# Low-part operands of the split-precision attention score products: full-height key remainders in both blocks, their storage, counts, and the SBUF space that pays for them

A Trainium2 kernel in raw Bass, reviewed for correctness before it was run.

## The reference

~~~python
import math
import jax, jax.numpy as jnp
from jax import lax
import numpy as np
D_MODEL = 1024
BATCH = 1
SEQ = 512
DEPTH = 1
CHUNK = 64
Q_BLOCK = 128
PLE_DIM = 256
D_MIX = D_MODEL
D_ATTN = D_MIX // 2
D_CONV = D_MIX - D_ATTN
N_HEADS_A = 4
HEAD_DIM_V = D_ATTN // N_HEADS_A
HEAD_DIM_QK = HEAD_DIM_V // 2
CONV_WIDTH = 3
N_IN_PARTS = 8
D_IN = 4 * D_ATTN + 4 * D_CONV
EPS = 1e-6
SUBLN_EPS = 1e-5
def rms_norm(x, gain, eps=EPS):
    xf = x.astype(jnp.float32)
    y = xf * lax.rsqrt(jnp.mean(xf * xf, axis=-1, keepdims=True) + eps)
    return (y * gain.astype(jnp.float32)).astype(x.dtype)
def alibi_slopes(n_heads):
    return jnp.exp2(-8.0 * jnp.arange(1, n_heads + 1, dtype=jnp.float32) / n_heads)
def diff_attention(q, k, v, lam, slopes):
    seq = q.shape[1]
    scale = HEAD_DIM_QK ** -0.5
    outs = []
    for q0 in range(0, seq, Q_BLOCK):
        k_end = q0 + Q_BLOCK
        t = jnp.arange(q0, k_end)
        s = jnp.arange(k_end)
        scores = jnp.einsum('bqhmd,bkhmd->bhmqk', q[:, q0:k_end], k[:, :k_end]).astype(jnp.float32) * scale
        dist = jnp.abs(t[:, None] - s[None, :]).astype(jnp.float32)
        allowed = (s[None, :] // CHUNK) <= (t[:, None] // CHUNK)
        bias = jnp.where(allowed[None], -slopes[:, None, None] * dist[None], -jnp.inf)
        probs = jax.nn.softmax(scores + bias[None, :, None], axis=-1)
        weights = probs[:, :, 0] - lam * probs[:, :, 1]
        outs.append(jnp.einsum('bhqk,bkhd->bqhd', weights.astype(v.dtype), v[:, :k_end]))
    return jnp.concatenate(outs, axis=1)
def first_inputs(seed: int = 0) -> dict:
    key = jax.random.key(seed)
    ks = jax.random.split(key, 16)
    f32 = jnp.float32
    x = jax.random.normal(ks[0], (BATCH, SEQ, D_MODEL), f32)
    p = jax.random.normal(ks[1], (DEPTH, BATCH, SEQ, PLE_DIM), f32)
    pre_norm_gain = 1.0 + 0.02 * jax.random.normal(ks[2], (DEPTH, D_MODEL), f32)
    w_in = jax.random.normal(ks[3], (DEPTH, D_MODEL, D_IN), f32) * D_MODEL ** -0.5
    lambda_q1 = 0.1 * jax.random.normal(ks[4], (DEPTH, HEAD_DIM_QK), f32)
    lambda_k1 = 0.1 * jax.random.normal(ks[5], (DEPTH, HEAD_DIM_QK), f32)
    lambda_q2 = 0.1 * jax.random.normal(ks[6], (DEPTH, HEAD_DIM_QK), f32)
    lambda_k2 = 0.1 * jax.random.normal(ks[7], (DEPTH, HEAD_DIM_QK), f32)
    subln_gain = 1.0 + 0.02 * jax.random.normal(ks[8], (DEPTH, HEAD_DIM_V), f32)
    conv_w = jax.random.normal(ks[9], (DEPTH, CONV_WIDTH, D_CONV), f32) * CONV_WIDTH ** -0.5
    w_out = jax.random.normal(ks[10], (DEPTH, D_MIX, D_MODEL), f32) * D_MIX ** -0.5
    post_norm_gain = 1.0 + 0.02 * jax.random.normal(ks[11], (DEPTH, D_MODEL), f32)
    w_ple_proj = jax.random.normal(ks[12], (DEPTH, PLE_DIM, D_MODEL), f32) * PLE_DIM ** -0.5
    ple_norm_gain = 1.0 + 0.02 * jax.random.normal(ks[13], (DEPTH, D_MODEL), f32)
    w_ple_gate = jax.random.normal(ks[14], (DEPTH, D_MODEL, D_MODEL), f32) * D_MODEL ** -0.5
    return {"x": x, "p": p, "pre_norm_gain": pre_norm_gain, "w_in": w_in,
            "lambda_q1": lambda_q1, "lambda_k1": lambda_k1, "lambda_q2": lambda_q2,
            "lambda_k2": lambda_k2, "subln_gain": subln_gain, "conv_w": conv_w,
            "w_out": w_out, "post_norm_gain": post_norm_gain, "w_ple_proj": w_ple_proj,
            "ple_norm_gain": ple_norm_gain, "w_ple_gate": w_ple_gate}
def first_block(x, p, pre_norm_gain, w_in, lambda_q1, lambda_k1, lambda_q2, lambda_k2,
              subln_gain, conv_w, w_out, post_norm_gain, w_ple_proj, ple_norm_gain, w_ple_gate):
    bsz, seq, _ = x.shape
    slopes = alibi_slopes(N_HEADS_A)
    for i in range(DEPTH):
        lambda_init = 0.8 - 0.6 * math.exp(-0.3 * i)
        h = rms_norm(x, pre_norm_gain[i])
        proj = h @ w_in[i]
        q, k, v, z_a, b_gate, c_gate, u, z_c = jnp.split(proj, N_IN_PARTS, axis=-1)
        q = q.reshape(bsz, seq, N_HEADS_A, 2, HEAD_DIM_QK)
        k = k.reshape(bsz, seq, N_HEADS_A, 2, HEAD_DIM_QK)
        v = v.reshape(bsz, seq, N_HEADS_A, HEAD_DIM_V)
        lam = (jnp.exp(jnp.sum((lambda_q1[i] * lambda_k1[i]).astype(jnp.float32)))
               - jnp.exp(jnp.sum((lambda_q2[i] * lambda_k2[i]).astype(jnp.float32)))
               + lambda_init)
        attn = diff_attention(q, k, v, lam, slopes)
        attn = rms_norm(attn, subln_gain[i], SUBLN_EPS) * (1.0 - lambda_init)
        attn = attn.reshape(bsz, seq, D_ATTN) * jax.nn.silu(z_a)
        g = c_gate * u
        g_pad = jnp.pad(g, ((0, 0), (CONV_WIDTH - 1, 0), (0, 0)))
        conv = conv_w[i, 0] * g_pad[:, 0:seq]
        for j in range(1, CONV_WIDTH):
            conv = conv + conv_w[i, j] * g_pad[:, j:j + seq]
        conv_out = b_gate * conv * jax.nn.silu(z_c)
        mixed = jnp.concatenate([attn, conv_out], axis=-1) @ w_out[i]
        x = x + rms_norm(mixed, post_norm_gain[i])
        e = rms_norm(p[i] @ w_ple_proj[i], ple_norm_gain[i])
        x = x + jax.nn.sigmoid(x @ w_ple_gate[i]) * e
    return x
DEPTH_2 = 2
N_A_LAYERS = DEPTH_2 // 2
N_B_LAYERS = DEPTH_2 - N_A_LAYERS
CHUNK_2 = 128
A_WIDTH = 2 * D_MODEL
A_GROUPS = 8
A_GROUP_CH = A_WIDTH // A_GROUPS
HEAD_DIM = 64
N_Q_HEADS = D_MODEL // HEAD_DIM
N_KV_HEADS = 4
Q_PER_KV = N_Q_HEADS // N_KV_HEADS
B_WIDTH = N_Q_HEADS * HEAD_DIM
KV_WIDTH = N_KV_HEADS * HEAD_DIM
WINDOW = 128
BLOCK = 128
def rms_norm_2(x, g):
    xf = x.astype(jnp.float32)
    y = xf * lax.rsqrt(jnp.mean(xf * xf, axis=-1, keepdims=True) + EPS)
    return (y * g.astype(jnp.float32)).astype(x.dtype)
def layer_norm(x, g, b):
    xf = x.astype(jnp.float32)
    mu = jnp.mean(xf, axis=-1, keepdims=True)
    var = jnp.mean(jnp.square(xf - mu), axis=-1, keepdims=True)
    y = (xf - mu) * lax.rsqrt(var + EPS)
    return (y * g.astype(jnp.float32) + b.astype(jnp.float32)).astype(x.dtype)
def alibi_slopes_2(n_heads):
    return jnp.asarray(np.array([2.0 ** (-8.0 * (h + 1) / n_heads) for h in range(n_heads)], dtype=np.float32))
def gmlp_mixer(h, w_in, ln_g, ln_b, w_s, b_s, w_out):
    bsz, s_len, _ = h.shape
    u, v, z = jnp.split(h @ w_in, 3, axis=-1)
    u = jax.nn.gelu(u)
    v = layer_norm(jax.nn.gelu(v), ln_g, ln_b)
    n_chunks = s_len // CHUNK_2
    v = v.reshape(bsz, n_chunks, CHUNK_2, A_GROUPS, A_GROUP_CH)
    causal = jnp.tril(jnp.ones((CHUNK_2, CHUNK_2), dtype=bool))
    w_causal = jnp.where(causal[None], w_s, 0.0).astype(v.dtype)
    s = jnp.einsum('gts,bnsgc->bntgc', w_causal, v) + b_s.T[:, :, None].astype(v.dtype)
    s = s.reshape(bsz, s_len, A_WIDTH)
    y = u * s * jax.nn.silu(z)
    return y @ w_out
def swa_mixer(h, k, v, w_in, sinks, w_out):
    bsz, s_len, _ = h.shape
    q, z = jnp.split(h @ w_in, 2, axis=-1)
    q = q * (HEAD_DIM ** -0.5)
    n_blocks = s_len // BLOCK
    q_blocks = q.reshape(bsz, n_blocks, BLOCK, N_KV_HEADS, Q_PER_KV, HEAD_DIM).transpose(1, 0, 2, 3, 4, 5)
    pad = jnp.zeros((bsz, BLOCK, N_KV_HEADS, HEAD_DIM), k.dtype)
    k_pad = jnp.concatenate([pad, k], axis=1)
    v_pad = jnp.concatenate([pad, v], axis=1)
    r = jnp.arange(BLOCK)[:, None]
    c = jnp.arange(2 * BLOCK)[None, :]
    dist = BLOCK + r - c
    in_window = (dist >= 0) & (dist < WINDOW)
    slopes = alibi_slopes_2(N_Q_HEADS).reshape(N_KV_HEADS, Q_PER_KV)
    alibi = -slopes[:, :, None, None] * dist.astype(jnp.float32)
    sink = sinks.astype(jnp.float32).reshape(N_KV_HEADS, Q_PER_KV)[None, :, :, None]
    def block_fn(args):
        i, qb = args
        start = i * BLOCK
        kb = lax.dynamic_slice_in_dim(k_pad, start, 2 * BLOCK, axis=1)
        vb = lax.dynamic_slice_in_dim(v_pad, start, 2 * BLOCK, axis=1)
        logits = jnp.einsum('btkgd,bskd->bkgts', qb, kb).astype(jnp.float32) + alibi
        valid = in_window & ((start - BLOCK + c) >= 0)
        logits = jnp.where(valid, logits, -jnp.inf)
        m = jnp.maximum(jnp.max(logits, axis=-1), sink)
        p = jnp.exp(logits - m[..., None])
        denom = jnp.sum(p, axis=-1) + jnp.exp(sink - m)
        o = jnp.einsum('bkgts,bskd->btkgd', p.astype(vb.dtype), vb).astype(jnp.float32)
        o = o / denom.transpose(0, 3, 1, 2)[..., None]
        return o.astype(h.dtype)
    out = lax.map(block_fn, (jnp.arange(n_blocks), q_blocks))
    out = out.transpose(1, 0, 2, 3, 4, 5).reshape(bsz, s_len, B_WIDTH)
    y = out * jax.nn.silu(z)
    return y @ w_out
def second_inputs(seed: int = 0) -> dict:
    key = jax.random.key(seed)
    ks = jax.random.split(key, 20)
    f32 = jnp.float32
    nrm = lambda k, shape, scale: jax.random.normal(k, shape, f32) * scale
    x = jax.random.normal(ks[0], (BATCH, SEQ, D_MODEL), f32)
    a_w_in = nrm(ks[1], (N_A_LAYERS, D_MODEL, 3 * A_WIDTH), D_MODEL ** -0.5)
    a_ln_g = 1.0 + nrm(ks[2], (N_A_LAYERS, A_WIDTH), 0.05)
    a_ln_b = nrm(ks[3], (N_A_LAYERS, A_WIDTH), 0.02)
    a_w_s = nrm(ks[4], (N_A_LAYERS, A_GROUPS, CHUNK_2, CHUNK_2), CHUNK_2 ** -0.5)
    a_b_s = 1.0 + nrm(ks[5], (N_A_LAYERS, A_GROUPS, CHUNK_2), 0.1)
    a_w_out = nrm(ks[6], (N_A_LAYERS, A_WIDTH, D_MODEL), A_WIDTH ** -0.5)
    a_pre_g = 1.0 + nrm(ks[7], (N_A_LAYERS, D_MODEL), 0.05)
    a_post_g = 1.0 + nrm(ks[8], (N_A_LAYERS, D_MODEL), 0.05)
    kv_norm_g = 1.0 + nrm(ks[9], (D_MODEL,), 0.05)
    w_k = nrm(ks[10], (D_MODEL, KV_WIDTH), D_MODEL ** -0.5)
    w_v = nrm(ks[11], (D_MODEL, KV_WIDTH), D_MODEL ** -0.5)
    b_w_in = nrm(ks[12], (N_B_LAYERS, D_MODEL, 2 * B_WIDTH), D_MODEL ** -0.5)
    b_sinks = nrm(ks[13], (N_B_LAYERS, N_Q_HEADS), 0.5)
    b_w_out = nrm(ks[14], (N_B_LAYERS, B_WIDTH, D_MODEL), B_WIDTH ** -0.5)
    b_pre_g = 1.0 + nrm(ks[15], (N_B_LAYERS, D_MODEL), 0.05)
    b_post_g = 1.0 + nrm(ks[16], (N_B_LAYERS, D_MODEL), 0.05)
    return {"x": x, "a_w_in": a_w_in, "a_ln_g": a_ln_g, "a_ln_b": a_ln_b, "a_w_s": a_w_s,
            "a_b_s": a_b_s, "a_w_out": a_w_out, "a_pre_g": a_pre_g, "a_post_g": a_post_g,
            "kv_norm_g": kv_norm_g, "w_k": w_k, "w_v": w_v, "b_w_in": b_w_in, "b_sinks": b_sinks,
            "b_w_out": b_w_out, "b_pre_g": b_pre_g, "b_post_g": b_post_g}
def second_block(x, a_w_in, a_ln_g, a_ln_b, a_w_s, a_b_s, a_w_out, a_pre_g, a_post_g,
              kv_norm_g, w_k, w_v, b_w_in, b_sinks, b_w_out, b_pre_g, b_post_g):
    bsz, s_len, _ = x.shape
    h = x
    k_shared = None
    v_shared = None
    for layer in range(DEPTH_2):
        if layer < N_A_LAYERS:
            i = layer
            y = gmlp_mixer(rms_norm_2(h, a_pre_g[i]), a_w_in[i], a_ln_g[i], a_ln_b[i],
                           a_w_s[i], a_b_s[i], a_w_out[i])
            h = h + rms_norm_2(y, a_post_g[i])
            if layer == N_A_LAYERS - 1:
                kv_in = rms_norm_2(h, kv_norm_g)
                k_shared = (kv_in @ w_k).reshape(bsz, s_len, N_KV_HEADS, HEAD_DIM)
                v_shared = (kv_in @ w_v).reshape(bsz, s_len, N_KV_HEADS, HEAD_DIM)
        else:
            j = layer - N_A_LAYERS
            y = swa_mixer(rms_norm_2(h, b_pre_g[j]), k_shared, v_shared,
                          b_w_in[j], b_sinks[j], b_w_out[j])
            h = h + rms_norm_2(y, b_post_g[j])
    return h
def setup_inputs(seed=0):
    out = dict(first_inputs(seed))
    for name, value in second_inputs(seed + 1).items():
        if name != "x":
            out[name + "_2"] = value
    return out
def reference(
    x, p, pre_norm_gain, w_in, lambda_q1, lambda_k1, lambda_q2, lambda_k2, subln_gain, conv_w,
    w_out, post_norm_gain, w_ple_proj, ple_norm_gain, w_ple_gate, a_w_in_2, a_ln_g_2, a_ln_b_2,
    a_w_s_2, a_b_s_2, a_w_out_2, a_pre_g_2, a_post_g_2, kv_norm_g_2, w_k_2, w_v_2, b_w_in_2,
    b_sinks_2, b_w_out_2, b_pre_g_2, b_post_g_2,
):
    x = first_block(
        x, p, pre_norm_gain, w_in, lambda_q1, lambda_k1, lambda_q2, lambda_k2, subln_gain,
        conv_w, w_out, post_norm_gain, w_ple_proj, ple_norm_gain, w_ple_gate,
    )
    return second_block(
        x, a_w_in_2, a_ln_g_2, a_ln_b_2, a_w_s_2, a_b_s_2, a_w_out_2, a_pre_g_2, a_post_g_2,
        kv_norm_g_2, w_k_2, w_v_2, b_w_in_2, b_sinks_2, b_w_out_2, b_pre_g_2, b_post_g_2,
    )
_drawn_inputs = setup_inputs
def setup_inputs(seed=0):
    import zlib
    import numpy as np
    out = dict(_drawn_inputs(seed))
    spreads = {}
    factors = {'lambda_k1': 2.773,
     'lambda_q2': 2.922,
     'subln_gain': 13.305,
     'post_norm_gain': 8.912,
     'ple_norm_gain': 17.183,
     'a_ln_g_2': 17.826,
     'a_ln_b_2': 42.163,
     'a_b_s_2': 4.994,
     'a_pre_g_2': 2.682,
     'a_post_g_2': 4.545,
     'kv_norm_g_2': 3.906,
     'b_sinks_2': 30.096,
     'b_pre_g_2': 4.098,
     'b_post_g_2': 17.644}
    for name, (base, spread) in spreads.items():
        noise = np.random.default_rng([zlib.crc32(name.encode()), seed]).standard_normal(out[name].shape)
        drawn = base * np.exp(spread * noise) if base else spread * noise
        out[name] = __import__('jax').numpy.asarray(drawn.astype(out[name].dtype))
    for name, factor in factors.items():
        out[name] = (out[name] * factor).astype(out[name].dtype)
    return out
~~~

## The kernel before

This version passed the check below.

Parts that the change does not touch are left out, as marked.

~~~python
import math
from contextlib import ExitStack
import concourse.bass as bass
from concourse import mybir
P = 128
S = 512
T = S // P
D = 1024
KD = D // P
HALF = 512
NH1, DV1, DQK1 = 4, 128, 64
LAM_INIT = 0.8 - 0.6 * math.exp(0.0)
AW = 2048
KA = AW // P
NG = 8
NQ, NKV, DH = 16, 4, 64
PLE = 256
EPS, SUBLN_EPS = 1e-6, 1e-5
MASKED = 1e30
SLOPE1 = [2.0 ** (-8.0 * (h + 1) / NH1) for h in range(NH1)]
SLOPE2 = [2.0 ** (-8.0 * (h + 1) / NQ) for h in range(NQ)]
UNIT = 2048
RAW = UNIT // 2
# ... lines 24 to 47 left out
UNITS = weight_units()
SLOTTED = [n for n, u in enumerate(UNITS) if u[0] != "v5"]
SLOT = {n: k % 2 for k, n in enumerate(SLOTTED)}
SLOT_BEFORE = {n: SLOTTED[k - 2] for k, n in enumerate(SLOTTED) if k >= 2}
UNIT_NO = {(s, j): n for n, (s, j, *_) in enumerate(UNITS)}
# ... lines 53 to 66 left out
HEADS = {("v", 0, 0, t): 2 for t in range(T)} | {("wo", 0, 0, t): 3 for t in range(T)}
HEADS |= {("gate", 1, 1, 3): 2, ("a1", 1, 1, 2): 2, ("a1", 1, 1, 3): 2}
def tensor_order():
# ... lines 70 to 101 left out
    o += [("T", "v4", c, kh, t) for c in range(1, 4) for kh in range(2) for t in range(T)]
    for half in range(2):
        for j in range(4 * half, 4 * half + 4):
            o += [("F", s, 2 * j + f) for s in ("z4", "u4") for f in range(2)]
            o += [("s4", 2 * j + f) for f in range(2)]
        o += [("T", f"a{half}", c, kh, t) for c in range(2 - half) for kh in range(2) for t in range(T)]
    o += [("T", "a1", 1, 0, t) for t in (0, 1, 2)] + [("T", "a1", 1, 1, t) for t in (0, 1)] + [("T", "a1", 1, 0, 3)]
    o += [("Th", "a1", 1, 1, 2)] + turn("n", 0) + [("T", "a1", 1, 1, 2), ("Th", "a1", 1, 1, 3)]
# ... lines 110 to 129 left out
ORDER = tensor_order()
BLOCK = {b: n + 1 for n, b in enumerate(ORDER)}
# ... lines 132 to 155 left out
def opens(b):
# ... lines 157 to 162 left out
    if b[0] == "pv":
        return STEPS1[b[1]][1] == 0
    return True
def previous_in_bank():
    last, before = {}, {}
# ... lines 168 to 173 left out
BEFORE = previous_in_bank()
def program(nc, x, p, pre_norm_gain, w_in, lambda_q1, lambda_k1, lambda_q2, lambda_k2, subln_gain,
# ... lines 176 to 179 left out
    ALU, ACT, AX = mybir.AluOpType, mybir.ActivationFunctionType, mybir.AxisListType
    MATRICES = {"w_in": w_in[0], "w_out": w_out[0], "w_ple_proj": w_ple_proj[0],
# ... lines 182 to 184 left out
    with ctx:
        sb = lambda name, shape, dt=f32: ctx.enter_context(nc.sbuf_tensor(name, shape, dt))
        sem = lambda name: ctx.enter_context(nc.semaphore(name))
        raw = sb("raw", [P, 4, RAW])
        whi = sb("whi", [P, 2, UNIT], f32r)
        wlo = sb("wlo", [P, 2, UNIT], f32r)
        with nc.sbuf_tensor("zg", [P, KD, S], f32) as zg:
            pass
        actA_lo = sb("actA_lo", [P, KD, S], f32r)
        with nc.sbuf_tensor("o5", [P, KD, S], f32) as o5:
            pass
        actA_hi = sb("actA_hi", [P, KD, S], f32r)
        actB_hi, actB_lo = sb("actB_hi", [P, KD, S], f32r), sb("actB_lo", [P, KD, S], f32r)
        resid = sb("resid", [P, T, D])
        with nc.sbuf_tensor("parts", [P, 4, AW], f32r) as parts:
            pass
        big = sb("big", [P, 4, AW])
        with nc.sbuf_tensor("rests", [P, 6, HALF], f32r) as rests:
            pass
        gain = sb("gain", [P, 3, D])
        tok = sb("tok", [P, 2, D])
        acc = sb("acc", [P, 2, HALF])
        th = sb("th", [P, HALF])
        with nc.sbuf_tensor("pT1", [P, HALF], f32r) as pT1:
            pass
        junk = sb("junk", [P, HALF])
        ident, ones = sb("ident", [P, P]), sb("ones", [P, P])
        lamv, lams = sb("lamv", [P, 4, DQK1]), sb("lams", [P, 8])
        subg, convc = sb("subg", [P, 2]), sb("convc", [P, 3, 4])
        lng, lnb = sb("lng", [P, KA]), sb("lnb", [P, KA])
        kvg, bg = sb("kvg", [P, KD]), sb("bg", [P, KD])
        sinks = sb("sinks", [P, NQ])
        ss = sb("ss", [P, 8, T, 4])
        ms = sb("ms", [P, 8, T])
        rstd = sb("rstd", [P, 8, T])
        mhalf = sb("mhalf", [P, 1])
        ss_attn, ms_attn, r_attn = (sb(n, [P, NH1, T]) for n in ("ss_attn", "ms_attn", "r_attn"))
        mx, nmx, rs, rr = sb("mx", [P, 4]), sb("nmx", [P, 4]), sb("rs", [P, 4]), sb("rr", [P, 4])
        esk, den = sb("esk", [P, 4]), sb("den", [P, 4])
        vsum, nmu = sb("vsum", [P, T, 4]), sb("nmu", [P, 2, T])
        with ExitStack() as place:
            small = lambda name, shape: place.enter_context(nc.sbuf_tensor(name, shape, f32))
            smA, smB, smC = small("smA", [P, D]), small("smB", [P, D]), small("smC", [P, D])
            gcv = small("gcv", [P, 2, 2 + S])
        with ExitStack() as place:
            place.enter_context(nc.sbuf_tensor("kept", [P, 2 * D + HALF], f32))
            pT3 = place.enter_context(nc.sbuf_tensor("pT3", [P, 3, HALF], f32r))
        v5hi, v5lo = sb("v5hi", [P, UNIT], f32r), sb("v5lo", [P, UNIT], f32r)
        iot = smC[:, 0:HALF].bitcast(mybir.dt.int32)
        psum = [ctx.enter_context(nc.psum_tensor(f"bank{b}", [P, HALF], f32)) for b in range(8)]
        qT, kT, vtok, zaT = big[:, 0], big[:, 1], big[:, 2], big[:, 3]
        tile = lambda region, n: region[:, n * HALF:(n + 1) * HALF]
        q1 = lambda h, m: parts[:, m, h * HALF:(h + 1) * HALF]
        k1 = lambda h, m: (actB_hi, actB_lo)[m][:, h, :]
        k1_rest = lambda h: rests[:, h, :]
        base1 = smB[:, 0:HALF]
        bias1 = lambda h: smA[:, (h % 2) * HALF:(h % 2 + 1) * HALF]
        prob1 = lambda m: tok[:, 0, m * HALF:(m + 1) * HALF]
        wgt1, wgtT1 = tok[:, 1, 0:HALF], tok[:, 1, HALF:D]
        ptok = smC
        e_sb = lambda t: big[:, t, 0:D]
        wsr = gcv[:, :, :].rearrange("p a b -> p (a b)")[:, 0:NG * P]
        wcT, rwB, bsB = smA, smB, smC
        part_ = lambda t, c: big[:, t, c * HALF:(c + 1) * HALF]
        v5 = lambda t, part: parts[:, t, D + 256 * part:D + 256 * (part + 1)]
        khi = lambda g: parts[:, g, D + 512:D + 1024]
        klo = lambda g: rests[:, g + 2 * (g // 2), :]
        q5 = lambda f, m: parts[:, 2 * (f // 2 % 2) + f % 2, m * HALF:(m + 1) * HALF]
        bias2 = lambda g: (smA if g % 2 == 0 else smB)[:, :].rearrange("p (h k) -> p h k", h=4)
        dist2 = smC[:, 0:256]
        prob2 = lambda s: tok[:, s % 2, :].rearrange("p (h k) -> p h k", h=4)
        pThi = lambda kt: pT3[:, kt, :]
        pTlo = lambda kt: pT1[:, :] if kt else pT3[:, 2, :]
        def halves_of(n, c):
            w = slice(c * HALF, (c + 1) * HALF)
            if UNITS[n][0] == "v5":
                return v5hi[:, w], v5lo[:, w]
            return whi[:, SLOT[n], w], wlo[:, SLOT[n], w]
        ACTS = {"x": (actA_hi, actA_lo), "p": (actA_hi, actA_lo), "x1": (actA_hi, actA_lo),
                "h": (actB_hi, actB_lo), "n": (actB_hi, actB_lo)}
        READS = {**dict.fromkeys(("q", "k", "v", "za", "b", "c", "u", "zc"), (actA_hi, actA_lo)),
# ... lines 266 to 277 left out
        BY_HALF = ("m1", "x2", "a", "f")
        NORMS = {n: k for k, n in enumerate(("x", "m1", "e", "x2", "ln", "a", "h3", "f"))}
# ... lines 280 to 288 left out
        base_step, lam_step, lam_exp, cols_scaled = (sem("base_step"), sem("lam_step"), sem("lam_exp"),
                                                     sem("cols_scaled"))
        q1_hi, q1_lo, k1_hi, k1_lo, v_copied = (sem("q1_hi"), sem("q1_lo"), sem("k1_hi"), sem("k1_lo"),
                                                sem("v_copied"))
        za_tanh, za_gated, c_copied, g_made = sem("za_tanh"), sem("za_gated"), sem("c_copied"), sem("g_made")
# ... lines 294 to 316 left out
        o5_copied = sem("o5_copied")
        z5_tanh, z5_gated, y5_made = sem("z5_tanh"), sem("z5_gated"), sem("y5_made")
        f_gained, out_ready = sem("f_gained"), sem("out_ready")
        def kt0_steps(s):
            g, b = STEPS2[s]
            return 3 * g + b
        def emptied(b):
            kind = b[0]
            if kind == "tr":
                name, t, j = b[1:]
                return lo[name], (2 * t + j if name != "p" else j) + 1
            if kind == "F":
                s, f = b[1:]
                if s == "k5":
                    return k5_lo, 4 * (f + 1)
                if s == "q5":
                    return q5_lo, 2 * (f + 1)
                if s in ("q", "k"):
                    return {"q": q1_lo, "k": k1_lo}[s], 2 * (f + 1)
                return {"za": za_gated, "c": c_copied, "u": g_made,
                        "b": b_mult, "zc": zc_gated, "z4": z4_gated, "u4": u4_gelu,
                        "z5": z5_gated}[s], f + 1
            if kind == "T":
                s, c, _, t = b[1:]
                return {"v": (v_copied, t + 1), "wo": (post_scaled, 2 * t + c + 1),
                        "gate": (gate_tanh, 4 * c + t + 1), "v4": (v_gelu, 4 * c + t + 1),
                        "a0": (part_copied, 4 * c + t + 1), "a1": (part_added, 4 * c + t + 1),
                        "f": (f_gained, 4 * c + t + 1)}[s]
            a = b[1]
            if kind == "t5":
                return (pt_lo[1], a + 1) if b[2] else (pt_lo[0], kt0_steps(a))
            return {"sc": (scored, 2 * a + b[-1] + 1), "tw": (wt_copied, a + 1),
                    "pv": (attn_copied, a // 4 + 1), "ta": (attn_out, a + 1),
                    "ple": (squared["e"], 2 * a + b[-1] + 1), "wt": (wct_copied, a + 1),
                    "rw": (rw_copied, a + 1), "s4": (s4_scaled, a + 1), "v5": (v5_lo, a + 1),
                    "s5": (s5_scored, 4 * a + 2 * b[-1] + 2), "o5": (o5_copied, 2 * a + 2)}[kind]
        def last_block(n):
# ... lines 354 to 363 left out
        def _(sp):
# ... lines 365 to 385 left out
            for n, v in enumerate((lambda_q1, lambda_k1, lambda_q2, lambda_k2)):
                sp.dma_start(lamv[:, n], spread(v[0:1, :], DQK1)).then_inc(small_in, 16)
            sp.dma_start(sinks[:, :], spread(b_sinks_2[0:1, :], NQ)).then_inc(small_in, 16)
            with nc.allow_non_contiguous_dma(reason="columns of gains, a few KB"):
# ... lines 390 to 423 left out
            for t in range(T):
                for c in range(2):
                    half = slice(c * HALF, (c + 1) * HALF)
                    sp.wait_ge(out_ready, 2 * t + c + 1)
                    sp.dma_start(out[0, t * P:(t + 1) * P, half], resid[:, t, half]).then_inc(stored, 16)
            sp.wait_ge(stored, 2 * 16 * T)
        @block.gpsimd
        def _(pool):
# ... lines 432 to 460 left out
            def split_half(n):
# ... lines 462 to 482 left out
                for i in range(2):
                    H, _ = halves_of(u, 2 * (n % 2) + i)
# ... lines 485 to 488 left out
                for i in range(2):
                    H, L = halves_of(u, 2 * (n % 2) + i)
                    pool.wait_ge(w_hi, 2 * n + i + 1)
                    ins = pool.tensor_tensor(L, src[:, i * HALF:(i + 1) * HALF], H.bitcast(f32), ALU.subtract)
                ins.then_inc(w_lo, 1)
            def mask_ws():
# ... lines 495 to 537 left out
        def _(act):
            A = nc.scalar.activation
# ... lines 540 to 580 left out
            for f in range(4):
                act.wait_ge(pe_block, BLOCK["F", "k", f])
                for m in range(2):
                    for half in range(2):
                        A(k1(f, m)[half * DQK1:(half + 1) * DQK1, :],
                          psum[bank_of(("F", "k", f))][m * DQK1:(m + 1) * DQK1, :], ACT.Copy).then_inc(k1_hi, 1)
            def job_out(i):
                s, f = JOBS1[i]
# ... lines 589 to 724 left out
            def h3_out(t):
                for c in range(2):
                    act.wait_ge(h3_ready, 2 * t + c + 1)
                    square("h3", t, c, resid[:, t, c * HALF:(c + 1) * HALF])
            for half in range(2):
                for j in range(4 * half, 4 * half + 4):
                    for f in range(2):
                        z4_out(2 * j + f)
                    for f in range(2):
                        u4_out(2 * j + f)
                    for f in (2 * j, 2 * j + 1):
                        act.wait_ge(y4_made, f + 1)
                        A(actA_hi[:, f % KD, :], acc[:, f % 2, :], ACT.Copy).then_inc(hi["y4"], 1)
                if half == 0:
                    for c in range(2):
                        for t in range(T):
                            act.wait_ge(pe_block, BLOCK["T", "a0", c, 1, t])
                            A(part_(t, c), psum[t + 4 * c][:, :], ACT.Copy).then_inc(part_copied, 1)
            def k5_out(j):
                act.wait_ge(pe_block, BLOCK["F", "k5", j])
                bank = psum[bank_of(("F", "k5", j))]
                for g in range(2):
                    for half in range(2):
                        A(khi(2 * j + g)[half * DH:(half + 1) * DH, :], bank[g * DH:(g + 1) * DH, :],
                          ACT.Copy).then_inc(k5_hi, 1)
            def q5_out(f):
# ... lines 751 to 753 left out
                for m in range(2):
                    rows = slice(m * DH, (m + 1) * DH)
                    A(q5(f, m)[rows, :], psum[bank_of(("F", "q5", f))][rows, :], ACT.Copy, scale=DH ** -0.5)\
                        .then_inc(q5_hi, 1)
            def turned_n(t):
# ... lines 759 to 786 left out
            for i in range(SLOTS2 + 2):
# ... lines 788 to 798 left out
                if 2 <= i < 18:
                    g, b = STEPS2[i - 2]
                    act.wait_ge(pe_block, BLOCK["o5", i - 2])
                    for m in range(2):
                        A(o5[m * DH:(m + 1) * DH, 2 * g:2 * g + 2, b * P:(b + 1) * P],
                          psum[3][0:DH, :].rearrange("p (f m s) -> p m f s", f=2, m=2)[:, m], ACT.Copy)\
                            .then_inc(o5_copied, 1)
                if i < 16:
# ... lines 807 to 821 left out
        def _(dve):
            V = nc.vector
            def rest(name, t, j):
# ... lines 825 to 828 left out
                H, L = ACTS[name]
                if name == "p":
                    V.tensor_tensor(L[:, j, :], bank, H[:, j, :].bitcast(f32), ALU.subtract).then_inc(lo[name], 1)
                else:
                    at = (slice(None), slice(4 * j, 4 * j + 4), slice(t * P, (t + 1) * P))
                    V.tensor_tensor(L[at], bank.rearrange("p (k c) -> p k c", k=4), H[at].bitcast(f32),
                                    ALU.subtract).then_inc(lo[name], 1)
            def normed(name, norm, t, g, turn):
                dve.wait_ge(rstd_ready[norm], t + 1)
# ... lines 838 to 866 left out
            dve.wait_ge(lam_exp, 1)
            V.tensor_tensor(lams[:, 4:5], lams[:, 3:4], lams[:, 2:3], ALU.subtract).then_inc(lam_step, 1)
            dve.wait_ge(lam_step, 3)
            V.tensor_scalar(lams[:, 5:6], lams[:, 4:5], -LAM_INIT, None, ALU.add).then_inc(lam_step, 1)
            V.tensor_scalar(subg[:, 1:2], subg[:, 0:1], 0.5 * (1.0 - LAM_INIT), None, ALU.mult).then_inc(cols_scaled, 1)
            V.tensor_scalar(convc[:, :, :], convc[:, :, :], 0.5, None, ALU.mult).then_inc(cols_scaled, 1)
            V.tensor_scalar(lng[:, :], lng[:, :], 0.5, None, ALU.mult).then_inc(cols_scaled, 1)
            V.tensor_scalar(lnb[:, :], lnb[:, :], 0.5, None, ALU.mult).then_inc(cols_scaled, 1)
            dve.wait_ge(base_step, 3)
            dve.wait_ge(tok_ready["x"], T)
            for f in range(NH1):
                for m in range(2):
                    own = slice(m * DQK1, (m + 1) * DQK1)
                    other = slice((1 - m) * DQK1, (2 - m) * DQK1)
                    dve.wait_ge(q1_hi, 2 * f + m + 1)
                    V.scalar_tensor_tensor(q1(f, m)[other, :], psum[bank_of(("F", "q", f))][own, :], DQK1 ** -0.5,
                                           q1(f, m)[own, :].bitcast(f32), ALU.mult, ALU.subtract).then_inc(q1_lo, 1)
            for f in range(NH1):
                for m in range(2):
                    own = slice(m * DQK1, (m + 1) * DQK1)
                    dve.wait_ge(k1_hi, 4 * f + 2 * m + 2)
                    V.tensor_tensor(k1_rest(f)[own, :], psum[bank_of(("F", "k", f))][own, :],
                                    k1(f, m)[own, :].bitcast(f32), ALU.subtract).then_inc(k1_lo, 1)
            def job_in(i):
                s, f = JOBS1[i]
                bank = psum[bank_of(("F", s, f))][:, :]
                g0 = gcv[:, f % 2, :]
                if s == "za":
                    dve.wait_ge(za_tanh, f + 1)
                    V.scalar_tensor_tensor(tile(zaT, f), th[:, :], 1.0, bank, ALU.add, ALU.mult)\
                        .then_inc(za_gated, 1)
                if s == "u":
                    dve.wait_ge(c_copied, f + 1)
                    dve.wait_ge(pe_block, BLOCK["F", s, f])
                    V.tensor_tensor(g0[:, 2:2 + S], bank, g0[:, 2:2 + S], ALU.mult).then_inc(g_made, 1)
                if s == "b":
                    a = acc[:, f % 2, :]
                    dve.wait_ge(cols_scaled, 2)
                    dve.wait_ge(g_made, f + 1)
                    if f >= 2:
                        dve.wait_ge(lo["conv"], f - 1)
# ... lines 908 to 923 left out
            def conv_lo(i):
                s, f = JOBS1[i]
                if s == "zc":
                    dve.wait_ge(hi["conv"], f + 1)
                    V.tensor_tensor(actB_lo[:, 4 + f, :], acc[:, f % 2, :], actB_hi[:, 4 + f, :].bitcast(f32),
                                    ALU.subtract).then_inc(lo["conv"], 1)
            def scores(i):
                h, qt = STEPS1[i]
# ... lines 932 to 956 left out
            for i in range(SLOTS1 + 2):
# ... lines 958 to 978 left out
                if i >= 7 and i % 4 == 3:
                    h = i // 4 - 1
                    dve.wait_ge(hi["attn"], h + 1)
                    V.tensor_tensor(actB_lo[:, h, :], tile(kT, h), actB_hi[:, h, :].bitcast(f32),
                                    ALU.subtract).then_inc(lo["attn"], 1)
            def post(name, done, t, g, ready):
                dve.wait_ge(rstd_ready[name], t + 1)
# ... lines 986 to 1010 left out
            def gate_in(c, t):
                n = 4 * c + t
                half = slice(c * HALF, (c + 1) * HALF)
                dve.wait_ge(gate_tanh, n + 1)
                dve.wait_ge(e_normed, t + 1)
                if n:
                    dve.wait_ge(x2_ready, n)
                V.scalar_tensor_tensor(acc[:, 0, :], th[:, :], 1.0, e_sb(t)[:, half], ALU.add, ALU.mult)\
                    .then_inc(gate_mult, 1)
                dve.wait_ge(gate_mult, n + 1)
                V.scalar_tensor_tensor(resid[:, t, half], acc[:, 0, :], 0.5, resid[:, t, half], ALU.mult,
                                       ALU.add).then_inc(x2_ready, 1)
            for t in range(T):
# ... lines 1024 to 1057 left out
            def s4_in(f):
# ... lines 1059 to 1078 left out
                V.tensor_tensor(acc[:, f % 2, :], acc[:, f % 2, :], s, ALU.mult).then_inc(y4_made, 1)
            for half in range(2):
                for j in range(4 * half, 4 * half + 4):
                    for f in range(2):
# ... lines 1083 to 1093 left out
                    for f in (2 * j, 2 * j + 1):
                        dve.wait_ge(hi["y4"], f + 1)
                        V.tensor_tensor(actA_lo[:, f % KD, :], acc[:, f % 2, :], actA_hi[:, f % KD, :].bitcast(f32),
                                        ALU.subtract).then_inc(lo["y4"], 1)
            def part_in(c, t):
                dve.wait_ge(pe_block, BLOCK["T", "a1", c, 1, t])
# ... lines 1100 to 1109 left out
            def h3_in(t):
                dve.wait_ge(rstd_ready["a"], t + 1)
                dve.wait_ge(a_gained, 4 + t + 1)
                for c in range(2):
                    half = slice(c * HALF, (c + 1) * HALF)
                    V.scalar_tensor_tensor(resid[:, t, half], gained(c)(t), rstd[:, NORMS["a"], t:t + 1],
                                           resid[:, t, half], ALU.mult, ALU.add).then_inc(h3_ready, 1)
            def rest_n(t):
                for j in range(2):
# ... lines 1119 to 1204 left out
            for j in range(2):
                bank = psum[bank_of(("F", "k5", j))]
                for g in range(2):
                    dve.wait_ge(k5_hi, 4 * j + 2 * g + 2)
                    own = slice(g * DH, (g + 1) * DH)
                    for half in range(2):
                        V.tensor_tensor(klo(2 * j + g)[half * DH:(half + 1) * DH, :], bank[own, :],
                                        khi(2 * j + g)[own, :].bitcast(f32), ALU.subtract).then_inc(k5_lo, 1)
            def q5_rest(f):
                for m in range(2):
                    own, other = slice(m * DH, (m + 1) * DH), slice((1 - m) * DH, (2 - m) * DH)
                    dve.wait_ge(q5_hi, 2 * f + m + 1)
                    V.scalar_tensor_tensor(q5(f, m)[other, :], psum[bank_of(("F", "q5", f))][own, :], DH ** -0.5,
                                           q5(f, m)[own, :].bitcast(f32), ALU.mult, ALU.subtract).then_inc(q5_lo, 1)
            q5_rest(0)
            q5_rest(1)
            dve.wait_ge(dist_made, 4)
            for i in range(SLOTS2 + 2):
                if i < 16:
                    scores2(i)
                for kt in ((0, 1) if STEPS2[i - 1][1] else (1,)) if 1 <= i < 17 else ():
                    dve.wait_ge(pt_hi[kt], i if kt else kt0_steps(i - 1))
                    V.tensor_tensor(pTlo(kt), psum[bank_of(("t5", i - 1, kt))][:, :], pThi(kt).bitcast(f32),
                                    ALU.subtract).then_inc(pt_lo[kt], 1)
                if i < 16:
                    probs2(i)
# ... lines 1231 to 1236 left out
                for f in (f for f in MEET2 if MEET2[f] == i - 1):
                    dve.wait_ge(hi["y5"], f + 1)
                    V.tensor_tensor(actA_lo[:, f, :], acc[:, f % 2, :], actA_hi[:, f, :].bitcast(f32),
                                    ALU.subtract).then_inc(lo["y5"], 1)
                for f in (f for f in MEET2 if MEET2[f] == i):
                    if f >= 2:
# ... lines 1243 to 1254 left out
            for t in range(T):
# ... lines 1256 to 1258 left out
                for c in range(2):
                    half = slice(c * HALF, (c + 1) * HALF)
                    V.scalar_tensor_tensor(resid[:, t, half], part_(t, c), rstd[:, NORMS["f"], t:t + 1],
                                           resid[:, t, half], ALU.mult, ALU.add).then_inc(out_ready, 1)
        @block.tensor
        def _(pe):
            M = nc.tensor.matmul
            def exact(out_, whi_, wlo_, xhi_, xlo_, start, stop):
                M(out_, whi_, xhi_, start=start, stop=False)
                M(out_, whi_, xlo_, start=False, stop=False)
                return M(out_, wlo_, xhi_, start=False, stop=stop)
            def weights_of(stage, j, first_half=False):
                n = UNIT_NO[stage, j]
                pe.wait_ge(w_lo, 2 * n + (1 if first_half else 2))
                return whi[:, SLOT[n], :], wlo[:, SLOT[n], :]
            def feature_major(kind, stage, f):
                H, L = weights_of(stage, f // 2)
                aH, aL = READS[stage]
                tokens = slice(0, S)
                if stage == "k5":
                    tokens = slice(0, S // 2) if kind == "Fa" else slice(S // 2, S)
                aH, aL = aH[:, :, tokens], aL[:, :, tokens]
                out_ = psum[bank_of(("F", stage, f))][:, tokens]
                first, last = (0, KD // 2) if kind == "Fk" else (KD // 2 * ((stage, f) in JOBS2), KD)
                for k in range(first, last):
                    c = slice(k * 256 + (f % 2) * P, k * 256 + (f % 2) * P + P)
                    ins = exact(out_, H[:, c], L[:, c], aH[:, k, :], aL[:, k, :], k == 0, k == KD - 1)
                return ins
            def token_major(stage, c, kh, t, head=False):
                first = HEADS.get((stage, c, kh, t), 0)
                H, L = weights_of(stage, 2 * c + kh, head and first <= 2)
                aH, aL = READS[stage]
                bank = bank_of(("T", stage, c, kh, t))
                rows = slice(t * P, (t + 1) * P)
                for k in range(first) if head else range(first, 4):
                    w = slice(k * HALF, (k + 1) * HALF)
                    a = 4 * kh + k
                    ins = exact(psum[bank][:, :], aH[:, a, rows], aL[:, a, rows], H[:, w], L[:, w],
                                kh == 0 and k == 0, kh == 1 and k == 3)
                return ins
# ... lines 1299 to 1309 left out
            def ready(b):
# ... lines 1311 to 1326 left out
                if kind in ("T", "Th"):
                    c, kh, t = b[2:]
                    if s == "v":
                        pe.wait_ge(lo["x"], 2 * t + 1 + kh)
                    if s == "wo":
                        pe.wait_ge(*((lo["attn"], NH1 - (kind == "Th")) if kh == 0 else (lo["conv"], 4)))
                    if s in ("gate", "v4"):
                        pe.wait_ge(lo["x1" if s == "gate" else "h"], 2 * t + 1 + kh)
                    if s in ("a0", "a1"):
                        pe.wait_ge(lo["y4"], KD * int(s[1]) + 4 * (kh + 1))
                    if s == "f":
                        pe.wait_ge(lo["y5"], 4 * (kh + 1))
                if kind == "ple":
                    pe.wait_ge(lo["p"], 2)
                if kind == "v5":
                    pe.wait_ge(lo["n"], 2 * (s + 1))
                if kind == "sc":
                    pe.wait_ge(q1_lo, 2 * (s // 4) + 2)
                    pe.wait_ge(k1_lo, 2 * (s // 4) + 2)
                if kind == "tw":
                    pe.wait_ge(weighed, s + 1)
                if kind == "pv":
                    pe.wait_ge(wt_copied, s + 1)
                    if s:
                        pe.wait_ge(attn_sq, s)
                    pe.wait_ge(v_copied, T)
                if kind == "ta":
                    pe.wait_ge(attn_normed, s + 1)
                if kind == "wt":
                    pe.wait_ge(ws_masked, 1)
                if kind == "rw":
                    pe.wait_ge(wct_copied, 2)
                if kind == "s4":
                    pe.wait_ge(v_normed, T)
                if kind == "s5":
                    pe.wait_ge(q5_lo, 4 * (s // 4) + 4)
                    pe.wait_ge(k5_lo, 8)
                if kind == "t5":
                    pe.wait_ge(prob5, 4 * (s + 1))
                if kind == "o5":
                    pe.wait_ge(v5_lo, T)
                    pe.wait_ge(pt_lo[1], s + 1)
                    if STEPS2[s][1]:
                        pe.wait_ge(pt_lo[0], kt0_steps(s))
            def work(b):
                kind = b[0]
                bank = psum[bank_of(b)]
                if kind == "tr":
                    return turn(*b[1:])
                if kind in ("F", "Fa", "Fk"):
                    return feature_major(*b)
                if kind in ("T", "Th"):
                    return token_major(*b[1:], head=kind == "Th")
                if kind == "sc":
                    i, m = b[1:]
                    h, qt = STEPS1[i]
                    rows = slice(m * DQK1, (m + 1) * DQK1)
                    n = (qt + 1) * P
                    q = q1(h, m)[:, qt * P:(qt + 1) * P]
                    M(bank[:, 0:n], q, k1(h, m)[:, 0:n], start=True, stop=False)
                    return M(bank[:, 0:n], q[rows], k1_rest(h)[rows, 0:n], start=False, stop=True)
                if kind == "tw":
                    for k in range(STEPS1[b[1]][1] + 1):
                        c = slice(k * P, (k + 1) * P)
                        ins = nc.tensor.transpose(bank[:, c], wgt1[:, c], ident[:, :])
                    return ins
                if kind == "pv":
                    h, qt = STEPS1[b[1]]
                    for k in range(qt + 1):
                        ins = M(bank[:, qt * P:(qt + 1) * P], wgtT1[:, k * P:(k + 1) * P],
                                tile(vtok, k)[:, h * P:(h + 1) * P], start=k == 0, stop=k == qt)
                    return ins
                if kind == "ta":
                    for k in range(T):
                        c = slice(k * P, (k + 1) * P)
                        ins = nc.tensor.transpose(bank[:, c], tile(qT, b[1])[:, c], ident[:, :])
                    return ins
                if kind == "ple":
                    t, c = b[1:]
                    H, L = weights_of("ple", 0)
                    rows = slice(t * P, (t + 1) * P)
                    for k in range(2):
                        w = slice(k * D + c * HALF, k * D + (c + 1) * HALF)
                        ins = exact(bank[:, :], actA_hi[:, k, rows], actA_lo[:, k, rows], H[:, w], L[:, w],
                                    k == 0, k == 1)
                    return ins
# ... lines 1413 to 1417 left out
                if kind == "rw":
                    return M(bank[:, :], ones[:, :], wcT[:, b[1] * HALF:(b[1] + 1) * HALF], start=True, stop=True)
                if kind == "s4":
                    f = b[1]
                    for n in range(T):
                        ins = M(bank[:, n * P:(n + 1) * P], big[:, n, f * P:(f + 1) * P],
                                wcT[:, (f // 2) * P:(f // 2 + 1) * P], start=True, stop=True)
                    return ins
                if kind == "v5":
                    t = b[1]
                    n = UNIT_NO["v5", 0]
                    pe.wait_ge(w_lo, 2 * n + 2)
                    rows = slice(t * P, (t + 1) * P)
                    for k in range(KD):
                        H, L = halves_of(n, k // 2)
                        w = slice((k % 2) * 256, (k % 2 + 1) * 256)
                        ins = exact(bank[:, 0:256], actB_hi[:, k, rows], actB_lo[:, k, rows], H[:, w], L[:, w],
                                    k == 0, k == KD - 1)
                    return ins
                if kind == "s5":
                    i, m = b[1:]
                    g, blk = STEPS2[i]
                    k0 = 0 if blk else P
                    keys = slice((blk - 1) * P + k0, (blk + 1) * P)
                    rows = slice(m * DH, (m + 1) * DH)
                    for j in range(2):
                        out_ = bank[:, j * 256 + k0:(j + 1) * 256]
                        q = q5(2 * g + j, m)[:, blk * P:(blk + 1) * P]
                        M(out_, q, khi(g)[:, keys], start=True, stop=False)
                        ins = M(out_, q[rows], klo(g)[rows, keys], start=False, stop=True)
                    return ins
                if kind == "t5":
                    i, kt = b[1:]
                    for h in range(4):
                        ins = nc.tensor.transpose(bank[:, h * P:(h + 1) * P],
                                                  prob2(i)[:, h, kt * P:(kt + 1) * P], ident[:, :])
                    return ins
                if kind == "o5":
                    g, blk = STEPS2[b[1]]
                    kts = (0, 1) if blk else (1,)
                    for kt in kts:
                        vH, vL = (v5(blk - 1 + kt, part)[:, g * DH:(g + 1) * DH] for part in range(2))
                        ins = exact(bank[0:DH, :], vH, vL, pThi(kt), pTlo(kt), kt == kts[0], kt == 1)
                    return ins
            pe.wait_ge(ident_made, 1)
            pe.wait_ge(ones_made, 1)
            for b in ORDER:
                if BEFORE.get(b) is not None:
                    pe.wait_ge(*emptied(BEFORE[b]))
                ready(b)
                work(b).then_inc(pe_block, 1)
_INS = ["x", "p", "pre_norm_gain", "w_in", "lambda_q1", "lambda_k1", "lambda_q2", "lambda_k2",
        "subln_gain", "conv_w", "w_out", "post_norm_gain", "w_ple_proj", "ple_norm_gain", "w_ple_gate",
        "a_w_in_2", "a_ln_g_2", "a_ln_b_2", "a_w_s_2", "a_b_s_2", "a_w_out_2", "a_pre_g_2",
        "a_post_g_2", "kv_norm_g_2", "w_k_2", "w_v_2", "b_w_in_2", "b_sinks_2", "b_w_out_2",
        "b_pre_g_2", "b_post_g_2"]
def kernel(**inputs):
    import numpy as np
    import concourse.bacc as bacc
    from concourse.bass_utils import run_bass_kernel_spmd
    nc = bacc.Bacc("TRN2", target_bir_lowering=False, num_devices=1)
    arrays, args = {}, []
    for name in _INS:
        a = np.ascontiguousarray(inputs[name])
        arrays[f"in_{name}"] = a
        args.append(nc.dram_tensor(f"in_{name}", a.shape, mybir.dt.from_np(a.dtype), kind="ExternalInput").ap())
    args.append(nc.dram_tensor("out_dram", (1, S, D), mybir.dt.float32, kind="ExternalOutput").ap())
    program(nc, *args)
    r = run_bass_kernel_spmd(nc, [arrays], core_ids=[0])
    return r.results[0]["out_dram"]
~~~

## The change

The second score matmul used only the 64 query rows with the rounded high part, so it ran at half contraction height and dropped the low-by-low product. The change stores the key remainder in both 64-row halves, one copy per head and map, and multiplies it by the whole query tile, as the high part already does. Block one now needs eight remainder tiles: six in `rests` and two in a new `rests2`. The DMA scratch is reduced to make room, and the `k1_lo` counts are doubled to match.

~~~diff
--- before.py
+++ after.py
@@ -229,15 +229,16 @@
         with ExitStack() as place:
             place.enter_context(nc.sbuf_tensor("kept", [P, 2 * D + HALF], f32))
             pT3 = place.enter_context(nc.sbuf_tensor("pT3", [P, 3, HALF], f32r))
         v5hi, v5lo = sb("v5hi", [P, UNIT], f32r), sb("v5lo", [P, UNIT], f32r)
+        rests2 = sb("rests2", [P, 2, HALF], f32r)
         iot = smC[:, 0:HALF].bitcast(mybir.dt.int32)
         psum = [ctx.enter_context(nc.psum_tensor(f"bank{b}", [P, HALF], f32)) for b in range(8)]
         qT, kT, vtok, zaT = big[:, 0], big[:, 1], big[:, 2], big[:, 3]
         tile = lambda region, n: region[:, n * HALF:(n + 1) * HALF]
         q1 = lambda h, m: parts[:, m, h * HALF:(h + 1) * HALF]
         k1 = lambda h, m: (actB_hi, actB_lo)[m][:, h, :]
-        k1_rest = lambda h: rests[:, h, :]
+        k1_rest = lambda h, m: rests[:, 2 * h + m, :] if h < 3 else rests2[:, m, :]
         base1 = smB[:, 0:HALF]
         bias1 = lambda h: smA[:, (h % 2) * HALF:(h % 2 + 1) * HALF]
         prob1 = lambda m: tok[:, 0, m * HALF:(m + 1) * HALF]
         wgt1, wgtT1 = tok[:, 1, 0:HALF], tok[:, 1, HALF:D]
@@ -331,9 +332,9 @@
                     return k5_lo, 4 * (f + 1)
                 if s == "q5":
                     return q5_lo, 2 * (f + 1)
                 if s in ("q", "k"):
-                    return {"q": q1_lo, "k": k1_lo}[s], 2 * (f + 1)
+                    return (q1_lo, 2 * (f + 1)) if s == "q" else (k1_lo, 4 * (f + 1))
                 return {"za": za_gated, "c": c_copied, "u": g_made,
                         "b": b_mult, "zc": zc_gated, "z4": z4_gated, "u4": u4_gelu,
                         "z5": z5_gated}[s], f + 1
             if kind == "T":
@@ -884,10 +885,12 @@
             for f in range(NH1):
                 for m in range(2):
                     own = slice(m * DQK1, (m + 1) * DQK1)
                     dve.wait_ge(k1_hi, 4 * f + 2 * m + 2)
-                    V.tensor_tensor(k1_rest(f)[own, :], psum[bank_of(("F", "k", f))][own, :],
-                                    k1(f, m)[own, :].bitcast(f32), ALU.subtract).then_inc(k1_lo, 1)
+                    for half in range(2):
+                        V.tensor_tensor(k1_rest(f, m)[half * DQK1:(half + 1) * DQK1, :],
+                                        psum[bank_of(("F", "k", f))][own, :], k1(f, m)[own, :].bitcast(f32),
+                                        ALU.subtract).then_inc(k1_lo, 1)
             def job_in(i):
                 s, f = JOBS1[i]
                 bank = psum[bank_of(("F", s, f))][:, :]
                 g0 = gcv[:, f % 2, :]
@@ -1341,9 +1344,9 @@
                 if kind == "v5":
                     pe.wait_ge(lo["n"], 2 * (s + 1))
                 if kind == "sc":
                     pe.wait_ge(q1_lo, 2 * (s // 4) + 2)
-                    pe.wait_ge(k1_lo, 2 * (s // 4) + 2)
+                    pe.wait_ge(k1_lo, 4 * (s // 4) + 4)
                 if kind == "tw":
                     pe.wait_ge(weighed, s + 1)
                 if kind == "pv":
                     pe.wait_ge(wt_copied, s + 1)
@@ -1379,13 +1382,12 @@
                     return token_major(*b[1:], head=kind == "Th")
                 if kind == "sc":
                     i, m = b[1:]
                     h, qt = STEPS1[i]
-                    rows = slice(m * DQK1, (m + 1) * DQK1)
                     n = (qt + 1) * P
                     q = q1(h, m)[:, qt * P:(qt + 1) * P]
                     M(bank[:, 0:n], q, k1(h, m)[:, 0:n], start=True, stop=False)
-                    return M(bank[:, 0:n], q[rows], k1_rest(h)[rows, 0:n], start=False, stop=True)
+                    return M(bank[:, 0:n], q, k1_rest(h, m)[:, 0:n], start=False, stop=True)
                 if kind == "tw":
                     for k in range(STEPS1[b[1]][1] + 1):
                         c = slice(k * P, (k + 1) * P)
                         ins = nc.tensor.transpose(bank[:, c], wgt1[:, c], ident[:, :])
@@ -1438,14 +1440,13 @@
                     i, m = b[1:]
                     g, blk = STEPS2[i]
                     k0 = 0 if blk else P
                     keys = slice((blk - 1) * P + k0, (blk + 1) * P)
-                    rows = slice(m * DH, (m + 1) * DH)
                     for j in range(2):
                         out_ = bank[:, j * 256 + k0:(j + 1) * 256]
                         q = q5(2 * g + j, m)[:, blk * P:(blk + 1) * P]
                         M(out_, q, khi(g)[:, keys], start=True, stop=False)
-                        ins = M(out_, q[rows], klo(g)[rows, keys], start=False, stop=True)
+                        ins = M(out_, q, klo(g)[:, keys], start=False, stop=True)
                     return ins
                 if kind == "t5":
                     i, kt = b[1:]
                     for h in range(4):
@@ -1474,9 +1475,9 @@
 def kernel(**inputs):
     import numpy as np
     import concourse.bacc as bacc
     from concourse.bass_utils import run_bass_kernel_spmd
-    nc = bacc.Bacc("TRN2", target_bir_lowering=False, num_devices=1)
+    nc = bacc.Bacc("TRN2", target_bir_lowering=False, num_devices=1, dynamic_dma_scratch_size=1024)
     arrays, args = {}, []
     for name in _INS:
         a = np.ascontiguousarray(inputs[name])
         arrays[f"in_{name}"] = a
~~~

## The check

The check is the build for the chip, then a run in the instruction-level simulator with its race detector on. The run must end, and the outputs must be finite and agree with the reference within bounds. The ways it can end:

A. it passes
B. a data race: two accesses to the same memory (SBUF, PSUM or DRAM) that nothing orders, a PSUM bank conflict among them
C. a semaphore race: a wait that different increments can meet, or an increment or clear that is not ordered with a wait and can change what the wait sees
D. deadlock or hang: instructions wait on each other for ever, whether the build finds the cycle, the simulator stops, or the run times out
E. NaN or inf turns up in an output or on the way
F. wrong values: finite, but they differ from the reference by more than the check allows
G. a read of memory that was never written or still holds another tile's data, or an access out of bounds
H. the build refuses the kernel: no space, an operand or instruction that the hardware rules do not allow, or a check of the builder such as low-precision accumulation
I. the chip stops the program with an error

## The review, before the run

**Counts.** The DVE loop over `f`, `m`, `half` increments `k1_lo` 4 times per head, 16 in all. The `sc` wait `4 * (s // 4) + 4` and `emptied` with `4 * (f + 1)` agree. `k1_hi` is unchanged: `4 * f + 2 * m + 2` covers both halves of `k1(f, m)`. Safe, unless an unseen line also waits on `k1_lo`.

**Algebra.** `q1(h, m)` holds the scaled high part on its own rows and the low part on the other rows. A remainder on both halves adds hi·lo and lo·lo, which is closer to the reference. Every row read is written. In block two both halves of `klo` were already written, and `k5_lo` reaches 2·2·2 = 8. Safe.

**Operands.** The two inputs of the new subtraction start on the same partition. The output may start on the other half, as `klo` already does. The score shapes agree.

**Space.** The named tensors up to `nmu` take about 196,200 bytes per partition, and `v5hi`/`v5lo` another 16,384. The Trainium skill's page "SBUF — State Buffer" leaves about 208 KiB after a 16 KiB DMA scratch, so the 4,096 bytes of `rests2` would not fit. With a 1,024-byte scratch they do, provided no Pool-queue DMA needs more.

**Where `rests2` lands.** Scopes that close at once hand their addresses to the next allocation; the overlays depend on this. `smA`, `smB`, `smC` and `gcv` start at some base X and are released. `kept`/`pT3`, and then `v5hi`/`v5lo`, start at X again.
- `smA`, `smB` and `smC` fill X to X+12288.
- `gcv` is `[P, 2, 2 + S]`, 1028 floats or 4112 bytes, so it ends at X+16400.
- `v5hi` and `v5lo` end at X+16384, and `rests2` starts there.

The last 16 bytes of `gcv`, which are `gcv[:, 1, 510:514]`, are therefore `rests2[:, 0, 0:4]`: the remainder of head 3, map 0, keys 0 to 3. Before the change nothing lay behind that overhang.

**Are both live together?** DVE writes `k1_rest(3, 0)` before the attention loop. PE reads it in `sc` steps 12 to 15. Meanwhile the convolution jobs use `gcv[:, f % 2]`: ACT copies `c` there, and DVE runs `V.tensor_tensor(g0[:, 2:2 + S], bank, g0[:, 2:2 + S], ALU.mult)`. For odd `f` the range 2:514 covers the shared columns.

JOBS1 is not shown. With weight units covering two features each, both natural orders put `c` for `f = 3` at job 13 and `u` for `f = 3` at job 15, beside head 3's steps.

The visible `sc` waits are `q1_lo`, `k1_lo` and the one that `emptied` gives for the previous bank user, mostly `scored`. None names `c_copied` or `g_made`. The ACT copy waits for its own PE block, which orders it after earlier score reads only. A score block issued soon after `F c 3` can read while ACT writes. If an indirect chain happened to order every pair, the low parts would be convolution values and the scores would be plainly wrong.

**Second suspicion.** `rests` occupies the same 12,288 bytes as `gain`. The old `k1_rest` used tiles 0 to 3, which are `gain[:, 0:2]`. The new one also writes tiles 4 and 5 for head 2, which are `gain[:, 2]`. The gain loads are not shown and did not change. If SP prefetches a gain there, nothing visible orders that DMA or its reader against the new writes.

**Least trusted place.** The placement of `rests2` against the tail of `gcv`, then `rests[:, 4:6]` over `gain[:, 2]`. Both point first to an unordered access, because values are compared only at the end.

A 7%, B 65%, C 1%, D 1%, E 1%, F 19%, G 2%, H 4%, I 0%.

Forecast: B

## The result

The version read memory that it had not written, or went out of bounds.

~~~text
RuntimeError: Attempt to read data for sbuf tensor rests2 (id: 59) accessed memory that's potentially conflicting with
  - gcv (line 226, 
~~~

## The repair

A later version passed the same check. Against the failing version:

~~~diff
--- before.py
+++ after.py
@@ -216,27 +216,27 @@
         sinks = sb("sinks", [P, NQ])
         ss = sb("ss", [P, 8, T, 4])
         ms = sb("ms", [P, 8, T])
         rstd = sb("rstd", [P, 8, T])
         mhalf = sb("mhalf", [P, 1])
         ss_attn, ms_attn, r_attn = (sb(n, [P, NH1, T]) for n in ("ss_attn", "ms_attn", "r_attn"))
         mx, nmx, rs, rr = sb("mx", [P, 4]), sb("nmx", [P, 4]), sb("rs", [P, 4]), sb("rr", [P, 4])
         esk, den = sb("esk", [P, 4]), sb("den", [P, 4])
         vsum, nmu = sb("vsum", [P, T, 4]), sb("nmu", [P, 2, T])
+        rests2 = sb("rests2", [P, 2, HALF], f32r)
         with ExitStack() as place:
             small = lambda name, shape: place.enter_context(nc.sbuf_tensor(name, shape, f32))
             smA, smB, smC = small("smA", [P, D]), small("smB", [P, D]), small("smC", [P, D])
             gcv = small("gcv", [P, 2, 2 + S])
         with ExitStack() as place:
             place.enter_context(nc.sbuf_tensor("kept", [P, 2 * D + HALF], f32))
             pT3 = place.enter_context(nc.sbuf_tensor("pT3", [P, 3, HALF], f32r))
         v5hi, v5lo = sb("v5hi", [P, UNIT], f32r), sb("v5lo", [P, UNIT], f32r)
-        rests2 = sb("rests2", [P, 2, HALF], f32r)
         iot = smC[:, 0:HALF].bitcast(mybir.dt.int32)
         psum = [ctx.enter_context(nc.psum_tensor(f"bank{b}", [P, HALF], f32)) for b in range(8)]
         qT, kT, vtok, zaT = big[:, 0], big[:, 1], big[:, 2], big[:, 3]
         tile = lambda region, n: region[:, n * HALF:(n + 1) * HALF]
         q1 = lambda h, m: parts[:, m, h * HALF:(h + 1) * HALF]
         k1 = lambda h, m: (actB_hi, actB_lo)[m][:, h, :]
         k1_rest = lambda h, m: rests[:, 2 * h + m, :] if h < 3 else rests2[:, m, :]
         base1 = smB[:, 0:HALF]
         bias1 = lambda h: smA[:, (h % 2) * HALF:(h % 2 + 1) * HALF]
~~~

## Which parts matter

Each of these was run through the same check:

- only the part of the repair at lines 225 to 225 (from `with ExitStack() as place:`) of the failing version: was refused by the build ("ValueError: Tensor name 'rests2' already used (TensorDebugInfo(tensor_name='rests2', format='NHC', shape=VecI64([128, 2, 512]))) /   line 1487, in kernel: program(nc, *args) /   line 234, in program: rests2 = sb("rests2", [P, 2, HALF], f32r)")

## Why

**The fault is one placement line.** `rests2 = sb("rests2", [P, 2, HALF], f32r)` stands directly after `v5hi` and `v5lo`. It reads like the next free place, but another tensor already reaches into it.

The overlays come from scopes that close at once: after `with ExitStack() as place:` ends, the next allocation starts at the same base again. Call that base X, in bytes per partition.

- `smA`, `smB` and `smC` take 3 × 4096 bytes, so they end at X+12288.
- `gcv` is `[P, 2, 2 + S]`: 2 × 514 × 4 = 4112 bytes, from X+12288 to X+16400.
- `kept` and `pT3` start at X again and are released.
- `v5hi` and `v5lo` take 2 × 8192 bytes, from X to X+16384.
- `rests2` then starts at X+16384.

So `gcv` overhangs the `v5` pair by 16 bytes. Before the change no tensor lay there. After it, `gcv[:, 1, 510:514]` and `rests2[:, 0, 0:4]` are the same bytes: the key remainder of head 3, map 0, keys 0 to 3.

**The order of events.** DVE writes `k1_rest(3, 0)` in the loop that stands before `def job_in(i):`, so every call of `job_in` comes later in DVE's program. For an odd `f`, its line `V.tensor_tensor(g0[:, 2:2 + S], bank, g0[:, 2:2 + S], ALU.mult)` covers columns 2 to 513, including the shared four. ACT's copy of `c`, which the in-place multiply takes as input, is left out above.

PE reads the remainder only in the second `sc` matmul, `k1_rest(h, m)[:, 0:n]`, after `pe.wait_ge(k1_lo, 4 * (s // 4) + 4)`. By then `rests2[:, 0]` has been written in full. Bytes that still count as `gcv`'s at that read were therefore most likely written through `gcv` after the remainder. The simulator refuses such a read: "rests2 (id: 59) accessed memory that's potentially conflicting with" `gcv (line 226,`.

**The repair.** It moves the same line above the first `place` scope. `rests2` gets 4096 bytes of its own, and X moves up behind it. `gcv` still overhangs `v5lo` by 16 bytes, but no tensor lies there. This cures the fault: the two tensors no longer share a byte, and the later version passed the whole check, race detector and values included.

The run of a part says little about the cause. With only the new line added, the build refused it with "Tensor name 'rests2' already used". The added and the deleted line are one move. The deletion alone would leave `k1_rest` naming a tensor that does not exist (not run).

**What has nothing to do with it.** The doubled `k1_lo` counts, the full-height matmuls in both blocks, the wider use of `rests` and `dynamic_dma_scratch_size=1024` all stayed in the passing version.

**Not settled.** The tool text is cut off, so further conflicting tensors may have been listed. It does not say which `gcv` write or which score step was involved. It also names no missing order between the write and the read. Whether the kernel would fit without the smaller DMA scratch was not run.

## On a chip

It would most likely do harm, judging by the code: no chip run is shown, and the job order is left out. If a `gcv` write lands between the remainder write and the score matmul, as the simulator's refusal suggests, four key columns of head 3, map 0 are multiplied with convolution data in place of the small remainder, and the scores come out finite and wrong. Nothing shown suggests that a chip would report it.

## The review in hindsight

The review named the cause exactly: `gcv` ending at X+16400, `rests2` starting at X+16384, and the shared `gcv[:, 1, 510:514]`. It chose B and gave G only 2%.

The step that went wrong is "Both point first to an unordered access, because values are compared only at the end." It argued from the race detector and the final comparison alone. For the ordered case it went straight to wrong values: "the low parts would be convolution values". The simulator also refuses a matmul's read of bytes that still belong to another tensor, and its message here names no missing order.

The code showed that this check could apply. The remainder loop stands before `def job_in(i):`, so the `gcv` multiply always follows it in DVE's program. A head 3 score read after such a multiply reads bytes last written under another name. That needs no guess about JOBS1 beyond one odd-`f` `u` job being done before a head 3 score read, whereas B needed a missing order in lines left out.

The second suspicion, `rests[:, 4:6]` over `gain[:, 2]`, was left unchanged by the repair, and that version passed.

## What to carry to other kernels

When a tensor is added behind allocations whose scopes close at once, compute the end of every tensor in each overlaid group, not only of the last one allocated; a 16-byte overhang that was harmless becomes shared memory. When two named tensors overlap and the wrong one was written last, expect this simulator to refuse a matmul's read of the shared bytes, as here, unless another check stops the run first. A tensor that must live beside an overlay belongs before the overlay's base, as the passing version places it, or past the end of every tensor in the overlaid group.
